# A change to a kernel

A Trainium2 kernel in raw Bass. Each change is traced through the code before it is run; then its result is given, and at the end why.

## The inputs

From the reference program:

~~~python
D_MODEL = 1024
BATCH = 1
SEQ = 256
DEPTH = 2
N_META = 16
RWKV_HEAD_DIM = 64
RWKV_WIDTH = D_MODEL // 4
RWKV_HEADS = RWKV_WIDTH // RWKV_HEAD_DIM
DECAY_LORA = 32
AAA_LORA = 32
GATE_LORA = 64
DIFF_QK_DIM = 64
DIFF_V_DIM = 2 * DIFF_QK_DIM
DIFF_WIDTH = D_MODEL // 2
DIFF_HEADS = DIFF_WIDTH // DIFF_V_DIM
CONV_WIDTH = D_MODEL - RWKV_WIDTH - DIFF_WIDTH
CONV_K = 3
ROPE_THETA = 500000.0
ROPE_DIM = DIFF_QK_DIM // 4
Q_BLOCK = 128
D_FF = 2816
N_EXPERTS = 8
TOP_K = 2
MOE_BLOCK = 256
N_DENSE = (DEPTH + 1) // 2
N_MOE = DEPTH // 2
NORM_EPS = 1e-6
RWKV_GN_EPS = 64e-5
SUBLN_EPS = 1e-5
NEG_INF = -1e30
RWKV_COLS = 3 * RWKV_WIDTH + DECAY_LORA + AAA_LORA + GATE_LORA
DIFF_COLS = 2 * DIFF_HEADS * 2 * DIFF_QK_DIM + DIFF_HEADS * DIFF_V_DIM
CONV_COLS = 3 * CONV_WIDTH
IN_COLS = RWKV_COLS + DIFF_COLS + CONV_COLS
kernel_name = "hymba_rwkv7_diffattn_shortconv_moe"
~~~

The reference program's inputs, by name, type and shape:

~~~text
x: float32 [1, 256, 1024]
meta_tokens: float32 [16, 1024]
mix_norm_g: float32 [2, 1024]
w_in: float32 [2, 1024, 3200]
tm_mu: float32 [2, 896]
tm_w0: float32 [2, 256]
tm_w_decay_up: float32 [2, 32, 256]
tm_a0: float32 [2, 256]
tm_w_a_up: float32 [2, 32, 256]
tm_w_g_up: float32 [2, 64, 256]
tm_k_k: float32 [2, 256]
tm_k_a: float32 [2, 256]
tm_r_k: float32 [2, 4, 64]
tm_gn_g: float32 [2, 256]
tm_gn_b: float32 [2, 256]
da_q_norm_g: float32 [2, 64]
da_k_norm_g: float32 [2, 64]
da_lambda_q1: float32 [2, 64]
da_lambda_k1: float32 [2, 64]
da_lambda_q2: float32 [2, 64]
da_lambda_k2: float32 [2, 64]
da_subln_g: float32 [2, 128]
sc_conv_w: float32 [2, 3, 256]
w_out: float32 [2, 1024, 1024]
ffn_norm_g: float32 [2, 1024]
ffn_w_gate: float32 [1, 1024, 2816]
ffn_w_up: float32 [1, 1024, 2816]
ffn_w_down: float32 [1, 2816, 1024]
router_w: float32 [1, 1024, 8]
moe_w_gate: float32 [1, 8, 1024, 2816]
moe_w_up: float32 [1, 8, 1024, 2816]
moe_w_down: float32 [1, 8, 2816, 1024]
~~~

## The kernel

This version passes the check below. Parts that the changes do not touch are left out, as marked.

~~~python
import math
from contextlib import ExitStack
from types import SimpleNamespace
import numpy as np
import concourse.bass as bass
from concourse import mybir
F32 = mybir.dt.float32
I32 = mybir.dt.int32
U32 = mybir.dt.uint32
ALU = mybir.AluOpType
ACT = mybir.ActivationFunctionType
AXX = mybir.AxisListType.X
P = 128
D = 1024
DC = D // P
SEQ = 256
META = 16
T = SEQ + META
TILES = [(0, 128), (128, 128), (256, 16)]
DEPTH = 2
HR, NR = 4, 64
RW = HR * NR
HD, DK = 4, 64
FF = 2816
FC = FF // P
NE = 8
TOPK = 2
IN_COLS = 3200
NCH = IN_COLS // P
RWKV_CH, Q_CH, K_CH, V_CH, BG_CH, CG_CH, U_CH = 0, 7, 11, 15, 19, 21, 23
LAM_INIT = [0.8 - 0.6 * math.exp(-0.3 * i) for i in range(DEPTH)]
NORM_EPS, GN_EPS, SUB_EPS = 1e-6, 64e-5, 1e-5
CH = 32
NCHUNK = -(-T // CH)
E_HALF = math.exp(-0.5)
CAP = 96
MAXO = (T * TOPK) // CAP
NIT = NE + MAXO + 1
NFLAG = NE * (-(-T // CAP) - 1)
SMALL_RING = 5
BIG_RING = 14
SLOT = 2048
PIECE = 2 * P
ROWS = 48
(MIXG, FFNG, MU, W0, A0, KK, KA, RK, GNG, GNB, QG, KG, SUBG, CONV, LAMQ, LAMK) = (
    0, 8, 16, 23, 25, 27, 29, 31, 33, 35, 37, 38, 39, 40, 46, 47)
CONSTS = ["ident", "ones", "blk", "rope", "m16t", "m16", "moff", "m32s", "m32i", "causal", "tri"]
WIDE = ["cos", "sin", "reset", "iota"]
# ... lines 49 to 79 left out
def build(nc, A, out):
    ctx = ExitStack()
    with ctx:
        def sb(name, shape, dt=F32):
            return ctx.enter_context(nc.sbuf_tensor(name, shape, dt))
        def sems(*names):
            return SimpleNamespace(**{n: ctx.enter_context(nc.semaphore(n)) for n in names})
        ps = ctx.enter_context(nc.psum_tensor("ps", [P, 8, 512], F32))
# ... lines 88 to 95 left out
        C = SimpleNamespace(**{n: cst[:, P * k:P * k + P] for k, n in enumerate(CONSTS)})
        o = P * len(CONSTS)
        cosT, sinT, resetT = (cst[:, o + k * T:o + (k + 1) * T] for k in range(3))
        iotaT = cst[:, o + 3 * T:o + 3 * T + wide]
        minus_half = sb("minus_half", [P, 1])
        msT = sb("msT", [P, 4 * T])
        rsT = sb("rsT", [P, 4 * T])
        small = sb("small", [P, 64])
        ARENA = 33250
        arena = sb("arena", [P, ARENA])
        used = [0]
        def carve(*shape):
            n = int(np.prod(shape))
            v = arena[:, used[0]:used[0] + n]
            used[0] += n
            assert used[0] <= ARENA, used[0]
            if len(shape) == 1:
                return v
            names = "abcd"[:len(shape)]
            return v.rearrange(f"p ({' '.join(names)}) -> p {' '.join(names)}",
                               **{n: s for n, s in zip(names, shape)})
# ... lines 117 to 164 left out
        def slot(s):
            return ring_small[:, s, :] if s < SMALL_RING else big[:, s - SMALL_RING, :]
        w_in, w_out = A["w_in"], A["w_out"]
        def cols_piece(w, n0, n):
            return w[:, n0:n0 + n].rearrange("(c p) n -> p c n", p=P)
        def rows_piece(w, r0):
            return w[r0:r0 + PIECE, :].rearrange("(c p) n -> p c n", p=P)
        def mixer_loads(l):
            for n0 in range(0, IN_COLS, PIECE):
                n = min(PIECE, IN_COLS - n0)
                yield cols_piece(w_in[l], n0, n), DC * n
            for n0 in range(0, D, PIECE):
                yield cols_piece(w_out[l], n0, PIECE), SLOT
        def ffn_loads(g, u, d):
            for s in range(FF // PIECE):
                yield cols_piece(g, s * PIECE, PIECE), SLOT
                yield cols_piece(u, s * PIECE, PIECE), SLOT
            for s in range(FF // PIECE):
                yield rows_piece(d, s * PIECE), SLOT
        MIXN, FFNN = -(-IN_COLS // PIECE) + D // PIECE, 3 * FF // PIECE
        STATIC = 2 * MIXN + FFNN
        slot_of, prior, filled = [], [], [0] * BIG_RING
# ... lines 187 to 207 left out
        loaded = [ctx.enter_context(nc.semaphore(f"piece_in_slot{s}")) for s in range(BIG_RING)]
        S = sems(
            "consts_in", "params_in", "x_in", "lora_w_in", "out_stored", "router_in",
            "minus_half_set", "pads_zero", "vcol_mm", "vcol_ready", "vhalf_ready", "dve_chain", "pool_chain",
            "x_mm", "h_ready", "sq_ready", "nsum_mm", "ms_ready", "rs_ready", "hn_ready",
            "pieces_used", "proj_mm", "proj_act", "proj_dve",
            "shift_d", "hx_ready", "lora_act", "lora_sig", "lora_mm", "lora_out",
            "decay_ready", "exp_ready", "kk_sq", "kk_mm", "bonus_pre", "bonus_mm", "til_ready",
# ... lines 216 to 229 left out
        def vc(l, k, n=1):
            return vcol[:, l * ROWS + k:l * ROWS + k + n]
        def bc(ap, n):
            return ap.unsqueeze(1).broadcast_to([ap.shape[0], n, ap.shape[1]])
        def tail(ap, n):
            return ap.unsqueeze(len(ap.shape)).broadcast_to(list(ap.shape) + [n])
        def cur(c0, n=1):
            return projT[:, c0:c0 + n, 2:T + 2]
        def prev(c0, k, n=1):
            return projT[:, c0:c0 + n, 2 - k:T + 2 - k]
        def lvl(per_tile, l, i):
            return (2 * per_tile[0] + per_tile[1]) * l + per_tile[0] * i
        LVM, LVA, LVD = (11, 8), (6, 5), (5, 3)
        NORMS = 7
        @block.sync
        def _(sp):
            sp.dma_start(cst[:], A["consts"]).then_inc(S.consts_in, 16)
            sp.dma_start(xTok[0:META, 0, :], A["meta_tokens"]).then_inc(S.x_in, 16)
            sp.dma_start(xTok[META:P, 0, :], A["x"][0, 0:P - META, :]).then_inc(S.x_in, 16)
            sp.dma_start(xTok[:, 1, :], A["x"][0, P - META:2 * P - META, :]).then_inc(S.x_in, 16)
            sp.dma_start(xTok[0:META, 2, :], A["x"][0, 2 * P - META:SEQ, :]).then_inc(S.x_in, 16)
            k = 0
            for stage in (mixer_loads(0),
                          ffn_loads(A["ffn_w_gate"][0], A["ffn_w_up"][0], A["ffn_w_down"][0]),
                          mixer_loads(1)):
                for src, width in stage:
                    s = slot_of[k]
                    if prior[k] is not None:
                        sp.wait_ge(S.pieces_used, prior[k] + 1)
                    if MIXN <= k < MIXN + FFNN and SMALL_RING <= s:
                        sp.wait_ge(S.h_ready, 2 * DC)
                    dst = slot(s)[:, 0:width].rearrange("p (c n) -> p c n", c=src.shape[1])
                    sp.dma_start(dst, src).then_inc(loaded[s], 16)
                    k += 1
            def item_loads(i, expert):
                pieces = ffn_loads(*(A[n][0, expert] for n in ("moe_w_gate", "moe_w_up", "moe_w_down")))
                for j, (src, width) in enumerate(pieces):
                    sp.wait_ge(S.pieces_used, i * FFNN + (STATIC + item_prior[j] + 1))
                    if j == SMALL_RING:
                        sp.wait_ge(S.h_ready, 4 * DC)
                    dst = slot(j % BIG_RING).rearrange("p (c n) -> p c n", c=src.shape[1])
                    sp.dma_start(dst, src).then_inc(loaded[j % BIG_RING], 16)
            with sp.Fori(0, NE) as i:
                item_loads(i, i)
            sp.wait_ge(S.table_ready, 1)
            n_items = sp.value_load(ntab[0:1, 0:1], min_val=NE, max_val=NE + MAXO)
            with sp.If(n_items > NE):
                with sp.Fori(NE, n_items) as i:
                    expert = sp.value_load(tab[0:1, 0, bass.ds(i, 1)], min_val=0, max_val=NE - 1)
                    item_loads(i, expert)
            for i, (dst, rows) in enumerate(((out[0, 0:P - META, :], (META, P)),
                                             (out[0, P - META:2 * P - META, :], (0, P)),
                                             (out[0, 2 * P - META:SEQ, :], (0, META)))):
                sp.wait_ge(S.out_act, i + 1)
                sp.wait_ge(S.out_dve, i + 1)
                sp.dma_start(dst, xTok[rows[0]:rows[1], i, :]).then_inc(S.out_stored, 16)
            sp.wait_ge(S.out_stored, 48)
        @block.gpsimd
        def _(pool):
            done = [0]
            def step(ins):
                done[0] += 1
                ins.then_inc(S.pool_chain, 1)
                pool.wait_ge(S.pool_chain, done[0])
            step(pool.memset(minus_half[:], -0.5))
            def inverse_root(k, n):
                pool.wait_ge(S.ms_ready, k)
                pool.tensor_tensor(rsT[:, 0:n], msT[:, 0:n], minus_half[:, 0:1].to_broadcast([P, n]),
                                   ALU.pow).then_inc(S.rs_ready, 1)
            for l in range(DEPTH):
                k = NORMS * l
                inverse_root(k + 1, T)
                pool.memset(projT[:, :, 0:2], 0.0).then_inc(S.pads_zero, 1)
                pool.wait_ge(S.pads_zero, l + 1)
                pool.wait_ge(S.proj_act, 13 * l + 4)
                pool.wait_ge(S.proj_dve, 12 * l + 3)
                pool.tensor_tensor(sqT[:, 0:7, :], prev(RWKV_CH, 1, 7), cur(RWKV_CH, 7),
                                   ALU.subtract).then_inc(S.shift_d, 1)
                inverse_root(k + 2, 2 * T)
                pool.wait_ge(S.proj_act, 13 * l + 13)
                pool.wait_ge(S.proj_dve, 12 * l + 12)
                step(pool.tensor_tensor(cur(CG_CH, 2), cur(CG_CH, 2), cur(U_CH, 2), ALU.mult))
                for j in range(3):
                    for c in range(2):
                        ins = pool.tensor_scalar((cvT if j else oT[:, 6:8, :])[:, c, :], prev(CG_CH + c, 2 - j)[:, 0, :],
                                                 vc(l, CONV + 2 * j + c), None, ALU.mult)
                        if c == 1:
                            step(ins)
                    if j:
                        step(pool.tensor_tensor(oT[:, 6:8, :], oT[:, 6:8, :], cvT, ALU.add))
                pool.tensor_tensor(oT[:, 6:8, :], oT[:, 6:8, :], cur(BG_CH, 2), ALU.mult).then_inc(S.oc_ready, 1)
                inverse_root(k + 3, 2 * T)
                for c in range(2):
                    pool.wait_ge(S.qg_ready, 8 * l + 4 * c + 4)
                    pool.tensor_tensor(cur(Q_CH + 4 * c, 4), hnT[:, 4 * c:4 * c + 4, :], bc(cosT, 4),
                                       ALU.mult).then_inc(S.qcos_ready, 1)
                inverse_root(k + 4, 4 * T)
                inverse_root(k + 5, 4 * T)
                inverse_root(k + 6, 4 * T)
                inverse_root(k + 7, T)
        @block.scalar
        def _(act):
            n_par = 0
            for l in range(DEPTH):
                b = l * ROWS
                def chunks(v):
                    return v.rearrange("(c p) -> c p", p=P)
# ... lines 337 to 351 left out
                                  A[name][l:l + 1, :]).then_inc(S.params_in, 16)
                    n_par += 1
            assert n_par == N_PARAMS
            act.wait_ge(S.lam_mm, 2)
            act.activation(small[:, 2:4], ps[:, 0, 0:2], ACT.Exp).then_inc(S.lam_exp, 1)
            act.activation(small[:, 4:6], ps[:, 1, 0:2], ACT.Exp).then_inc(S.lam_exp, 1)
            def squares(idx):
                for k in range(2):
                    act.wait_ge(S.h_ready, DC * idx + 4 * (k + 1))
                    act.activation(sqT[:, 4 * k:4 * k + 4, :], hT[:, 4 * k:4 * k + 4, :],
                                   ACT.Square).then_inc(S.sq_ready, 1)
            def rwkv_lora(l):
                act.wait_ge(S.hx_ready, 7 * l + 1)
                act.activation(lora[0:32, :], hxT[0:32, 6, :], ACT.Tanh).then_inc(S.lora_act, 1)
                act.activation(lora[64:128, :], hxT[64:128, 6, :], ACT.Tanh, scale=0.5).then_inc(S.lora_act, 1)
                act.activation(lora[32:64, :], hxT[32:64, 6, :], ACT.Copy).then_inc(S.lora_act, 1)
            def rwkv_lora_out(l):
                act.wait_ge(S.vhalf_ready, DEPTH)
                for k, dst in ((0, eT), (1, aT)):
                    act.wait_ge(S.lora_mm, 3 * l + k + 1)
                    for p in range(2):
                        act.activation(dst[:, p, :], ps[:, 2 + 2 * k + p, 0:T], ACT.Tanh, scale=0.5,
                                       bias=vhalf[:, l, 2 * k + p:2 * k + p + 1]).then_inc(S.lora_out, 1)
                act.wait_ge(S.lora_mm, 3 * l + 3)
                act.activation(gT, ps[:, 6:8, 0:T], ACT.Copy).then_inc(S.lora_out, 1)
            def rwkv_exp(l):
                act.wait_ge(S.decay_ready, l + 1)
                act.activation(PtT, cumT, ACT.Exp, scale=-1.0).then_inc(S.exp_ready, 1)
                act.activation(AtT, AtT, ACT.Exp, scale=-1.0).then_inc(S.exp_ready, 1)
                act.activation(KtT, cumT, ACT.Exp).then_inc(S.exp_ready, 1)
                act.activation(KhT[:, :, 0:256], KhT[:, :, 0:256], ACT.Exp).then_inc(S.exp_ready, 1)
            def rwkv_tok(l):
                k = 0
                for i, (t0, n) in enumerate(TILES):
                    for bank, dst in ((2, tokAV), (3, tokBK))[:2 if i < 2 else 1]:
                        k += 1
                        act.wait_ge(S.tok_mm, 5 * l + k)
                        act.activation(dst[0:n, i], ps[0:n, bank, :].rearrange("p (a b) -> p a b", a=2),
                                       ACT.Copy).then_inc(S.tok_ready, 1)
            def rwkv_levels(l, i):
                t0, n = TILES[i]
                g = 3 * l + i
                at = lvl(LVM, l, i)
                def copy(dst, bank, need):
                    act.wait_ge(S.lvl_mm, at + need)
                    act.activation(dst[0:n, :, 0:n], ps[0:n, bank, :].rearrange("p (h t) -> p h t", h=4)[:, :, 0:n],
                                   ACT.Copy).then_inc(S.lvl_act, 1)
                copy(mt2, 4, 1)
                copy(m2, 5, 2)
                act.wait_ge(S.q1_ready, g + 1)
                copy(mt16, 4, 4)
                copy(m16, 5, 5)
                copy(m2, 5, 7)
                if i < 2:
                    copy(mt2, 4, 9)
                act.wait_ge(S.wt_mm, 3 * g + 1)
                act.activation(wT[:, :, t0:t0 + n], ps[:, 4, 0:256].rearrange("p (a t) -> p a t", a=2)[:, :, 0:n],
                               ACT.Copy).then_inc(S.wt_act, 1)
                act.wait_ge(S.wt_mm, 3 * g + 3)
                act.activation(zTok[0:n, i], ps[0:n, 6, 0:256], ACT.Copy).then_inc(S.wt_act, 1)
            def group_norm(l):
                act.wait_ge(S.y_mm, l + 1)
                act.activation(eT[0:64], ps[0:64, 4:8:2, 0:T], ACT.Copy).then_inc(S.y_sb, 1)
                act.activation(eT[64:128], ps[64:128, 5:8:2, 0:T], ACT.Copy).then_inc(S.y_sb, 1)
                act.wait_ge(S.gn_cent, l + 1)
                act.activation(cumT, eT, ACT.Square).then_inc(S.gn_sq, 1)
            def attention(l):
                for k in range(2):
                    act.activation(sqT[:, 4 * k:4 * k + 4, :], cur(Q_CH + 4 * k, 4), ACT.Square).then_inc(S.qk_sq, 1)
                for k, g in ((0, QG), (1, KG)):
                    for c in range(4):
                        act.activation(hnT[:, 4 * k + c, :], cur(Q_CH + 4 * k + c)[:, 0, :], ACT.Copy,
                                       scale=vc(l, g)).then_inc(S.qg_ready, 1)
                for i, (t0, n) in enumerate(TILES):
                    act.wait_ge(S.vt_mm, 3 * l + i + 1)
                    act.activation(vTok[0:n, i], ps[0:n, 6, :], ACT.Copy).then_inc(S.vt_ready, 1)
                for u in range(12):
                    h, i = u // 3, u % 3
                    t0, n = TILES[i]
                    b, m = u % 2, t0 + n
                    act.wait_ge(S.mx_ready, 12 * l + u + 1)
                    for c in range(2):
                        act.activation(prob[0:n, b, c, 0:m], ps[0:n, 2 * b + c, 0:m], ACT.Exp, scale=DK ** -0.5,
                                       bias=stat[0:n, b, c:c + 1],
                                       accum_out=stat[0:n, b, 2 + c:3 + c]).then_inc(S.p_ready, 1)
                    if i == 0 and h:
                        output(l, h - 1)
                output(l, 3)
            def output(l, h):
                act.wait_ge(S.o_mm, 4 * l + h + 1)
                act.activation(oat[:, h, :], ps[:, 7, 0:T], ACT.Copy).then_inc(S.o_sb, 1)
                act.wait_ge(S.o_sb, 4 * l + h + 1)
                act.activation(sqT[:, h, :], oat[:, h, :], ACT.Square).then_inc(S.osq_ready, 1)
            def silu(f, n, need):
                act.wait_ge(S.gu_mm, need)
                act.activation(sg[:, f % 2, 0:n], ps[:, f % 2, 0:n], ACT.Silu).then_inc(S.silu_ready, 1)
            for l in range(DEPTH):
                act.wait_ge(S.h_ready, DC * (2 * l + 1))
                act.dma_start(lora_w[0:32, :], A["tm_w_decay_up"][l]).then_inc(S.lora_w_in, 16)
                act.dma_start(lora_w[32:64, :], A["tm_w_a_up"][l]).then_inc(S.lora_w_in, 16)
                act.dma_start(lora_w[64:128, :], A["tm_w_g_up"][l]).then_inc(S.lora_w_in, 16)
                squares(2 * l)
                for n in range(0, NCH, 2):
                    act.wait_ge(S.proj_mm, NCH * l + n + 1)
                    act.activation(projT[:, n, 2:T + 2], ps[:, 0, 0:T], ACT.Copy).then_inc(S.proj_act, 1)
                    if n == 6:
                        rwkv_lora(l)
                    if n == 10:
                        rwkv_lora_out(l)
                    if n == 16:
                        rwkv_exp(l)
                rwkv_tok(l)
                for i in range(3):
                    rwkv_levels(l, i)
                group_norm(l)
                attention(l)
                squares(2 * l + 1)
                if l == 0:
                    for f in range(FC):
                        silu(f, T, f + 1)
            act.wait_ge(S.hn_ready, 4 * DC)
            act.dma_start(router, A["router_w"][0].rearrange("(c p) e -> p c e", p=P)).then_inc(S.router_in, 16)
            for k in range(0, 6, 2):
# ... lines 475 to 484 left out
            with act.Fori(0, n_items) as i:
# ... lines 486 to 492 left out
                act.wait_ge(S.down_mm, 2 * i + DC + 1)
                act.activation(yE[0:CAP, 0:512], ps[0:CAP, 4, :], ACT.Copy).then_inc(S.y_act, 1)
            for i, (t0, n) in enumerate(TILES):
                act.wait_ge(S.out_mm, 2 * i + 1)
                act.activation(xTok[0:n, i, 0:512], ps[0:n, 2 * (i % 2), :], ACT.Copy).then_inc(S.out_act, 1)
        @block.vector
        def _(dve):
            done = [0]
            def step(ins):
                done[0] += 1
                ins.then_inc(S.dve_chain, 1)
                dve.wait_ge(S.dve_chain, done[0])
            def mean_square(k, banks, n, scale, eps, op0=ALU.mult, op1=ALU.add):
                dve.tensor_scalar(msT[:, 0:n * T].rearrange("p (c t) -> p c t", c=n), ps[:, banks:banks + n, 0:T],
                                  scale, eps, op0, op1).then_inc(S.ms_ready, 1)
            def rs(n):
                return rsT[:, 0:n * T].rearrange("p (c t) -> p c t", c=n)
            def norm(idx, g):
                l = idx // 2
                dve.wait_ge(S.nsum_mm, idx + 1)
                mean_square(0, 7, 1, 1.0 / D, NORM_EPS)
                dve.wait_ge(S.rs_ready, NORMS * l + (1 if idx % 2 == 0 else 7))
                for c in range(DC):
                    dve.scalar_tensor_tensor(out=hnT[:, c, :], in0=hT[:, c, :], scalar=vc(l, g + c), in1=rsT[:, 0:T],
                                             op0=ALU.mult, op1=ALU.mult).then_inc(S.hn_ready, 1)
            def hx(l, c):
                dve.scalar_tensor_tensor(out=hxT[:, c, :], in0=sqT[:, c, :], scalar=vc(l, MU + c),
                                         in1=cur(c)[:, 0, :], op0=ALU.mult, op1=ALU.add).then_inc(S.hx_ready, 1)
            R, K, V = hxT[:, 0:2, :], hxT[:, 2:4, :], hxT[:, 4:6, :]
            def prep(l, n):
# ... lines 523 to 525 left out
                if n == 7:
# ... lines 527 to 529 left out
                    dve.tensor_scalar(lora[64:128, :], lora[64:128, :], 0.5, 0.5, ALU.mult,
                                      ALU.add).then_inc(S.lora_sig, 1)
                if n == 9:
                    for c in (0, 1, 4, 5):
# ... lines 534 to 551 left out
                if n == 15:
                    for p in range(2):
                        step(dve.tensor_scalar(bT[:, p, :], aT[:, p, :], -1.0, vc(l, KA + p), ALU.add, ALU.mult))
                    step(dve.scalar_tensor_tensor(out=K, in0=bT, scalar=1.0, in1=K, op0=ALU.add, op1=ALU.mult))
                    dve.wait_ge(S.kk_mm, l + 1)
                    mean_square(0, 2, 2, 1e-24, None, ALU.max, ALU.bypass)
                if n == 17:
                    for p in range(2):
                        ins = dve.scalar_tensor_tensor(out=bonusT[:, p, :], in0=R[:, p, :], scalar=vc(l, RK + p),
                                                       in1=K[:, p, :], op0=ALU.mult, op1=ALU.mult)
                    ins.then_inc(S.bonus_pre, 1)
                    dve.wait_ge(S.rs_ready, NORMS * l + 2)
                    step(dve.tensor_tensor(kkT, kkT, rs(2), ALU.mult))
                    step(dve.tensor_tensor(bT, kkT, aT, ALU.mult))
                if n == 19:
# ... lines 567 to 581 left out
            def quad(bank, n):
                return ps[0:n, bank, :].rearrange("p (h t) -> p h t", h=4)[:, :, 0:n]
            def masked(dst, bank, mask, n):
                for q in range(2):
                    ins = dve.tensor_tensor(dst[0:n, q::2, 0:n],
                                            ps[0:n, bank + q, 0:256].rearrange("p (a t) -> p a t", a=2)[:, :, 0:n],
                                            bc(mask[0:n, 0:n], 2), ALU.mult)
                ins.then_inc(S.mat_ev, 1)
            def matrices(l, i):
# ... lines 591 to 599 left out
                dve.tensor_tensor(qm[0:n, :, 0:n], mt16[0:n, :, 0:n], bc(C.ident[0:n, 0:n], 4),
                                  ALU.add).then_inc(S.q1_ready, 1)
                dve.wait_ge(S.mat_mm, at + 3)
                masked(ntm, 6, C.m32s, n)
# ... lines 604 to 608 left out
                def add_to_q(need, have):
                    dve.wait_ge(S.lvl_mm, lm + need)
                    if have:
                        dve.wait_ge(S.lvl_dve, ld + have)
                    dve.tensor_tensor(qm[0:n, :, 0:n], quad(6, n), qm[0:n, :, 0:n], ALU.add).then_inc(S.lvl_dve, 1)
                add_to_q(3, 0)
                add_to_q(6, 1)
# ... lines 616 to 622 left out
            def chain(l):
                dve.wait_ge(S.wt_act, 6 * l + 6)
                for c in range(NCHUNK):
# ... lines 626 to 642 left out
                    else:
                        step(dve.tensor_tensor(pst, stT[:, c], tail(PtT[:, :, CH * c + CH - 1], NR), ALU.mult))
                        dve.wait_ge(S.st_mm, 8 * l + c + 1)
                        dve.tensor_tensor(stT[:, c + 1], new, pst, ALU.add).then_inc(S.st_ready, 1)
                    dve.wait_ge(S.st_ready, 8 * l + c + 1)
            def group_norm(l):
                dve.wait_ge(S.gn_mm, 2 * l + 1)
                dve.scalar_tensor_tensor(out=eT, in0=ps[:, 0:2, 0:T], scalar=-1.0 / NR, in1=eT, op0=ALU.mult,
                                         op1=ALU.add).then_inc(S.gn_cent, 1)
                dve.wait_ge(S.gn_mm, 2 * l + 2)
                mean_square(0, 2, 2, 1.0 / NR, GN_EPS)
                dve.wait_ge(S.rs_ready, NORMS * l + 3)
                step(dve.tensor_tensor(eT, eT, rs(2), ALU.mult))
                for p in range(2):
                    step(dve.tensor_scalar(eT[:, p, :], eT[:, p, :], vc(l, GNG + p), vc(l, GNB + p), ALU.mult, ALU.add))
                step(dve.tensor_tensor(eT, eT, bonusT, ALU.add))
                dve.tensor_tensor(oT[:, 0:2, :], eT, gT, ALU.mult).then_inc(S.oa_ready, 1)
            def qk_norm_rope(l):
                for k in range(2):
                    x = cur(Q_CH + 4 * k, 4)
                    y = hnT[:, 4 * k:4 * k + 4, :]
                    dve.wait_ge(S.qk_mm, 2 * l + k + 1)
                    mean_square(0, 4 * k, 4, 1.0 / DK, NORM_EPS)
                    dve.wait_ge(S.rot_mm, 2 * l + k + 1)
                    dve.wait_ge(S.qcos_ready, 2 * l + k + 1)
                    step(dve.tensor_tensor(y, ps[:, 4 * k:4 * k + 4, 0:T], bc(sinT, 4), ALU.mult))
                    step(dve.tensor_tensor(x, x, y, ALU.add))
                    dve.wait_ge(S.rs_ready, NORMS * l + 4 + k)
                    dve.tensor_tensor(x, x, rs(4), ALU.mult).then_inc(S.qk_ready, 1)
            def softmax(l):
                def maxima(u):
                    i = u % 3
                    t0, n = TILES[i]
                    b, m = u % 2, t0 + n
                    dve.wait_ge(S.sc_mm, 12 * l + u + 1)
                    step(dve.tensor_reduce(stat[0:n, b, 4:6], ps[0:n, 2 * b:2 * b + 2, 0:m], AXX, ALU.max))
                    dve.tensor_scalar(stat[0:n, b, 0:2], stat[0:n, b, 4:6], -DK ** -0.5, None,
                                      ALU.mult).then_inc(S.mx_ready, 1)
                def difference(u):
                    i = u % 3
                    t0, n = TILES[i]
                    b, m = u % 2, t0 + n
                    dve.wait_ge(S.p_ready, 24 * l + 2 * u + 2)
                    step(dve.reciprocal(stat[0:n, b, 2:4], stat[0:n, b, 2:4]))
                    step(dve.tensor_scalar(stat[0:n, b, 3:4], stat[0:n, b, 3:4], small[0:n, 6 + l:7 + l], None, ALU.mult))
                    step(dve.tensor_scalar(scaled[0:n, 0:m], prob[0:n, b, 1, 0:m], stat[0:n, b, 3:4], None, ALU.mult))
                    if u >= 2:
                        dve.wait_ge(S.pt_mm, 12 * l + u - 1)
                    dve.scalar_tensor_tensor(out=pd[0:n, b, 0:m], in0=prob[0:n, b, 0, 0:m], scalar=stat[0:n, b, 2:3],
                                             in1=scaled[0:n, 0:m], op0=ALU.mult,
                                             op1=ALU.subtract).then_inc(S.pd_ready, 1)
                def turned(u):
                    h, i = u // 3, u % 3
                    t0, n = TILES[i]
                    dve.wait_ge(S.pt_mm, 12 * l + u + 1)
                    if i == 0 and h >= 2:
                        dve.wait_ge(S.o_mm, 4 * l + h - 1)
                    w = min(i + 1, 2)
                    ins = dve.tensor_copy(pT[:, h % 2, 0:w, t0:t0 + n],
                                          ps[:, 6, :].rearrange("p (k t) -> p k t", t=P)[:, 0:w, 0:n])
                    if i == 2:
                        ins = dve.tensor_copy(pT[0:n, h % 2, 2, t0:t0 + n], ps[0:n, 6, 2 * P:2 * P + n])
                    ins.then_inc(S.pt_ready, 1)
                for u in range(14):
                    if u < 12:
                        maxima(u)
                    if 1 <= u < 13:
                        difference(u - 1)
                    if u >= 2:
                        turned(u - 2)
                dve.wait_ge(S.ob_mm, l + 1)
                mean_square(0, 0, 4, 1.0 / P, SUB_EPS)
                dve.wait_ge(S.rs_ready, NORMS * l + 6)
                dve.scalar_tensor_tensor(out=oT[:, 2:6, :], in0=oat, scalar=small[:, 8 + l:9 + l], in1=rs(4),
                                         op0=ALU.mult, op1=ALU.mult).then_inc(S.ob_ready, 1)
            def hidden(f, n, need):
                dve.wait_ge(S.silu_ready, need)
                dve.tensor_tensor(hid[:, f, 0:n], ps[:, 2 + f % 2, 0:n], sg[:, f % 2, 0:n],
                                  ALU.mult).then_inc(S.hid_ready, 1)
            for c in range(DC):
                dve.wait_ge(S.x_mm, c + 1)
                dve.tensor_copy(hT[:, c, :], ps[:, c % 2, 0:T]).then_inc(S.h_ready, 1)
            dve.wait_ge(S.vcol_mm, 1)
            dve.tensor_copy(vcol[:], ps[:, 2, 0:DEPTH * ROWS]).then_inc(S.vcol_ready, 1)
            dve.wait_ge(S.vcol_ready, 1)
            for l in range(DEPTH):
                dve.tensor_scalar(vhalf[:, l, :], vc(l, W0, 4), 0.5, None, ALU.mult).then_inc(S.vhalf_ready, 1)
                dve.tensor_scalar(small[:, 8 + l:9 + l], vc(l, SUBG), 1.0 - LAM_INIT[l], None, ALU.mult)
                dve.tensor_tensor(small[:, l:l + 1], vc(l, LAMQ), vc(l, LAMK), ALU.mult).then_inc(S.lam_prod, 1)
# ... lines 732 to 735 left out
            for l in range(DEPTH):
# ... lines 737 to 747 left out
                for c in range(DC):
                    dve.wait_ge(S.wout_mm, DC * l + c + 1)
                    dve.tensor_tensor(hT[:, c, :], ps[:, c % 2, 0:T], hT[:, c, :], ALU.add).then_inc(S.h_ready, 1)
                norm(2 * l + 1, FFNG)
                if l == 0:
# ... lines 753 to 801 left out
            def one_hot(k):
                e = dve.value_load(tab[0:1, 0, bass.ds(k, 1)], min_val=0, max_val=NE - 1)
                first = dve.value_load(tab[0:1, 1, bass.ds(k, 1)], min_val=0, max_val=wide - CAP)
                for i, (t0, n) in enumerate(TILES):
                    slots = iotaT[0:n, bass.ds(first, CAP)]
                    place = posx[0:n, i, bass.ds(e, 1)]
                    dve.tensor_scalar(oneh[0:n, i, :], slots, place, None, ALU.is_equal)
                    ins = dve.tensor_scalar(gateh[0:n, i, :], slots, place, gates[0:n, i, bass.ds(e, 1)],
                                            ALU.is_equal, ALU.mult)
                ins.then_inc(S.oneh_ready, 1)
# ... lines 812 to 830 left out
        def _(pe):
            mm = pe.matmul
            used_pieces = [0]
            def group(out, pairs, start=True, stop=True, **kw):
                pairs = list(pairs)
                for k, (a, b) in enumerate(pairs):
                    ins = mm(out, a, b, start=start and k == 0, stop=stop and k == len(pairs) - 1, **kw)
                return ins
            def piece_view(k, n):
                return slot(slot_of[k])[:, 0:DC * n].rearrange("p (c n) -> p c n", c=DC)
            def norm_sum(idx):
                for c in range(DC):
                    if c % 4 == 0:
                        pe.wait_ge(S.sq_ready, 2 * idx + c // 4 + 1)
                    ins = mm(ps[:, 7, 0:T], C.ones, sqT[:, c, :], start=c == 0, stop=c == DC - 1)
                ins.then_inc(S.nsum_mm, 1)
# ... lines 847 to 865 left out
            def rwkv_lora(l):
                pe.wait_ge(S.lora_w_in, 48 * (l + 1))
                pe.wait_ge(S.lora_act, 3 * l + 3)
                pe.wait_ge(S.lora_sig, l + 1)
                for k, (a, b) in enumerate(((0, 32), (32, 64), (64, 128))):
                    for p in range(2):
                        ins = mm(ps[:, 2 + 2 * k + p, 0:T], lora_w[a:b, P * p:P * p + P], lora[a:b, :],
                                 start=True, stop=True)
                    ins.then_inc(S.lora_mm, 1)
            def head_sums(bank, x, signal):
                for p in range(x.shape[1]):
                    ins = mm(ps[:, bank + p, 0:T], C.blk, x[:, p, :], start=True, stop=True)
                ins.then_inc(signal, 1)
            def token_rows(l):
                V = hxT[:, 4:6, :]
# ... lines 881 to 897 left out
                def products(bank, x, y):
                    for p in range(2):
                        for q in range(2):
                            ins = mm(ps[0:n, bank + q, P * p:P * p + n], x[64 * q:64 * q + 64, p, t0:t0 + n],
                                     y[64 * q:64 * q + 64, p, t0:t0 + n], start=True, stop=True)
                    ins.then_inc(S.mat_mm, 1)
                def quad(bank, x, y):
                    for h in range(4):
                        ins = mm(ps[0:n, bank, P * h:P * h + n], x[0:n, h, 0:n], y[0:n, h, 0:n], start=True, stop=True)
                    ins.then_inc(S.lvl_mm, 1)
# ... lines 908 to 1000 left out
            def attention(l):
# ... lines 1002 to 1013 left out
                    head_sums(4 * k, sqT[:, 4 * k:4 * k + 4, :], S.qk_mm)
                for k in range(2):
                    pe.wait_ge(S.qg_ready, 8 * l + 4 * k + 4)
                    pe.wait_ge(S.ms_ready, NORMS * l + 4 + k)
                    for c in range(4):
                        ins = mm(ps[:, 4 * k + c, 0:T], C.rope, hnT[:, 4 * k + c, :], start=True, stop=True)
                    ins.then_inc(S.rot_mm, 1)
# ... lines 1021 to 1033 left out
                def turn(u):
                    h, i = u // 3, u % 3
                    t0, n = TILES[i]
                    pe.wait_ge(S.pd_ready, 12 * l + u + 1)
                    if u:
                        pe.wait_ge(S.pt_ready, 12 * l + u)
                    for k in range(i + 1):
                        k0, kn = TILES[k]
                        ins = pe.transpose(ps[0:kn, 6, P * k:P * k + n], pd[0:n, u % 2, k0:k0 + kn], C.ident[0:n, 0:n])
                    ins.then_inc(S.pt_mm, 1)
                def values(h):
                    pe.wait_ge(S.pt_ready, 12 * l + 3 * h + 3)
                    if h:
                        pe.wait_ge(S.o_sb, 4 * l + h)
                    for k, (k0, kn) in enumerate(TILES):
                        ins = mm(ps[:, 7, k0:T], vTok[0:kn, k, P * h:P * h + P], pT[0:kn, h % 2, k, k0:T],
                                 start=k == 0, stop=k == 2, skip_group_check=True)
                    ins.then_inc(S.o_mm, 1)
# ... lines 1052 to 1115 left out
            for l in range(DEPTH):
# ... lines 1117 to 1138 left out
                if l == 0:
                    def piece(j):
                        k = MIXN + j
                        return slot(slot_of[k]), loaded[slot_of[k]], 16 * load_value[k]
# ... lines 1143 to 1158 left out
                    pe.sem_inc(S.pieces_used, 1)
            pe.wait_ge(S.hn_ready, 4 * DC)
            pe.wait_ge(S.router_in, 16)
            for i, (t0, n) in enumerate(TILES):
# ... lines 1163 to 1182 left out
            with pe.Fori(0, n_items) as it:
                def piece(j):
                    s = j % BIG_RING
                    return slot(s), loaded[s], it * (16 * per_item[s]) + 16 * (filled[s] + j // BIG_RING + 1)
                pe.wait_ge(S.oneh_ready, it + 1)
                pe.wait_ge(S.h_item, DC * it)
                for c in range(DC):
                    ins = group(ps[:, 6 + c // 4, CAP * (c % 4):CAP * (c % 4) + CAP],
                                ((hnTok[0:n, i, P * c:P * c + P], oneh[0:n, i, :])
                                 for i, (t0, n) in enumerate(TILES)))
                    if c % 4 == 3:
                        ins.then_inc(S.gather_mm, 1)
                pe.wait_ge(S.y_act, it)
                for i, (t0, n) in enumerate(TILES):
                    ins = pe.transpose(ps[0:CAP, 4, t0:t0 + n], gateh[0:n, i, :], C.ident[0:n, 0:n])
                ins.then_inc(S.gt_mm, 1)
                def ready(z, c):
                    if z == 0 and c == 0:
                        pe.wait_ge(S.xe_act, it + 1)
                    if z == 0 and c == 4:
                        pe.wait_ge(S.xe_dve, it + 1)
                gate_up(xe, CAP, it * FC + FC, piece, ready)
                pe.wait_ge(S.gt_ready, it + 1)
                for f in range(FC):
                    w, is_in, in_value = piece(FC + f // 2)
# ... lines 1208 to 1210 left out
                    if f == 0:
                        pe.wait_ge(S.hid_ready, it * FC + (2 * FC - 2))
                    if f == FC - 2:
                        pe.wait_ge(S.hid_ready, it * FC + 2 * FC)
                    for z in range(2):
                        ins = mm(ps[0:CAP, 4 + z, :], hid[:, f, 0:CAP], w[:, f % 2, 512 * z:512 * z + 512],
# ... lines 1217 to 1219 left out
                    if f % 2 and f < FC - 1:
                        ins.then_inc(S.pieces_used, 1)
                pe.wait_ge(S.down_mm, 2 * it + (DC + 2))
                pe.sem_inc(S.pieces_used, 1)
                for c in range(DC):
                    if c == 0:
                        pe.wait_ge(S.y_act, it + 1)
                    if c == 4:
                        pe.wait_ge(S.y_dve, it + 1)
                    if c >= 2:
                        pe.wait_ge(S.h_item, DC * it + (c - 1))
                    mm(ps[:, 6 + c % 2, 0:T], yE[0:CAP, P * c:P * c + P], gateT[0:CAP, :],
                       start=True, stop=True).then_inc(S.scat_mm, 1)
            pe.wait_ge(S.h_item, DC * n_items)
            for i, (t0, n) in enumerate(TILES):
                if i == 2:
                    pe.wait_ge(S.out_act, 1)
# ... lines 1237 to 1242 left out
N_PARAMS = DEPTH * 20
_OUT = (1, SEQ, D)
def kernel(**inputs):
# ... lines 1246 to 1249 left out
    for name, value in list(inputs.items()) + [("consts", constants())]:
        a = np.ascontiguousarray(value)
        arrays[f"in_{name}"] = a
        A[name] = nc.dram_tensor(f"in_{name}", a.shape, mybir.dt.from_np(a.dtype), kind="ExternalInput").ap()
    out = nc.dram_tensor("out_0", _OUT, F32, kind="ExternalOutput").ap()
# ... lines 1255 to 1258 left out
~~~

## The check

Each version is built for the chip and then run in the instruction-level simulator with its race detector on. The run must end, and the outputs must be finite and agree with the reference within bounds. A version can fail by a data race, a semaphore race, a deadlock, NaN or inf, wrong values, a read of memory that it has not written, or a refusal by the build. The simulator fills memory that was never written with NaN and refuses most reads of bytes that still belong to an earlier tile.

## Change 1, to the kernel above

~~~diff
--- before.py
+++ after.py
@@ -97,7 +97,7 @@
         o = P * len(CONSTS)
         cosT, sinT, resetT = (cst[:, o + k * T:o + (k + 1) * T] for k in range(3))
         iotaT = cst[:, o + 3 * T:o + 3 * T + wide]
-        minus_half = sb("minus_half", [P, 1])
+        epsT = sb("epsT", [P, 3])
         msT = sb("msT", [P, 4 * T])
         rsT = sb("rsT", [P, 4 * T])
         small = sb("small", [P, 64])
@@ -208,8 +208,8 @@
         loaded = [ctx.enter_context(nc.semaphore(f"piece_in_slot{s}")) for s in range(BIG_RING)]
         S = sems(
             "consts_in", "params_in", "x_in", "lora_w_in", "out_stored", "router_in",
-            "minus_half_set", "pads_zero", "vcol_mm", "vcol_ready", "vhalf_ready", "dve_chain", "pool_chain",
-            "x_mm", "h_ready", "sq_ready", "nsum_mm", "ms_ready", "rs_ready", "hn_ready",
+            "eps_set", "pads_zero", "vcol_mm", "vcol_ready", "vhalf_ready", "dve_chain", "pool_chain",
+            "x_mm", "h_ready", "sq_ready", "nsum_mm", "root_ready", "kk_max", "rs_ready", "hn_ready",
             "pieces_used", "proj_mm", "proj_act", "proj_dve",
             "shift_d", "hx_ready", "lora_act", "lora_sig", "lora_mm", "lora_out",
             "decay_ready", "exp_ready", "kk_sq", "kk_mm", "bonus_pre", "bonus_mm", "til_ready",
@@ -291,21 +291,16 @@
                 done[0] += 1
                 ins.then_inc(S.pool_chain, 1)
                 pool.wait_ge(S.pool_chain, done[0])
-            step(pool.memset(minus_half[:], -0.5))
-            def inverse_root(k, n):
-                pool.wait_ge(S.ms_ready, k)
-                pool.tensor_tensor(rsT[:, 0:n], msT[:, 0:n], minus_half[:, 0:1].to_broadcast([P, n]),
-                                   ALU.pow).then_inc(S.rs_ready, 1)
+            for k, eps in enumerate((NORM_EPS, GN_EPS, SUB_EPS)):
+                step(pool.memset(epsT[:, k:k + 1], eps))
+            pool.sem_inc(S.eps_set, 1)
             for l in range(DEPTH):
-                k = NORMS * l
-                inverse_root(k + 1, T)
                 pool.memset(projT[:, :, 0:2], 0.0).then_inc(S.pads_zero, 1)
                 pool.wait_ge(S.pads_zero, l + 1)
                 pool.wait_ge(S.proj_act, 13 * l + 4)
                 pool.wait_ge(S.proj_dve, 12 * l + 3)
                 pool.tensor_tensor(sqT[:, 0:7, :], prev(RWKV_CH, 1, 7), cur(RWKV_CH, 7),
                                    ALU.subtract).then_inc(S.shift_d, 1)
-                inverse_root(k + 2, 2 * T)
                 pool.wait_ge(S.proj_act, 13 * l + 13)
                 pool.wait_ge(S.proj_dve, 12 * l + 12)
                 step(pool.tensor_tensor(cur(CG_CH, 2), cur(CG_CH, 2), cur(U_CH, 2), ALU.mult))
@@ -318,15 +313,10 @@
                     if j:
                         step(pool.tensor_tensor(oT[:, 6:8, :], oT[:, 6:8, :], cvT, ALU.add))
                 pool.tensor_tensor(oT[:, 6:8, :], oT[:, 6:8, :], cur(BG_CH, 2), ALU.mult).then_inc(S.oc_ready, 1)
-                inverse_root(k + 3, 2 * T)
                 for c in range(2):
                     pool.wait_ge(S.qg_ready, 8 * l + 4 * c + 4)
                     pool.tensor_tensor(cur(Q_CH + 4 * c, 4), hnT[:, 4 * c:4 * c + 4, :], bc(cosT, 4),
                                        ALU.mult).then_inc(S.qcos_ready, 1)
-                inverse_root(k + 4, 4 * T)
-                inverse_root(k + 5, 4 * T)
-                inverse_root(k + 6, 4 * T)
-                inverse_root(k + 7, T)
         @block.scalar
         def _(act):
             n_par = 0
@@ -360,6 +350,12 @@
                     act.wait_ge(S.h_ready, DC * idx + 4 * (k + 1))
                     act.activation(sqT[:, 4 * k:4 * k + 4, :], hT[:, 4 * k:4 * k + 4, :],
                                    ACT.Square).then_inc(S.sq_ready, 1)
+            def root(banks, n, scale, eps):
+                act.activation(msT[:, 0:n * T].rearrange("p (c t) -> p c t", c=n), ps[:, banks:banks + n, 0:T],
+                               ACT.Sqrt, scale=scale, bias=epsT[:, eps:eps + 1]).then_inc(S.root_ready, 1)
+            def norm_root(idx):
+                act.wait_ge(S.nsum_mm, idx + 1)
+                root(7, 1, 1.0 / D, 0)
             def rwkv_lora(l):
                 act.wait_ge(S.hx_ready, 7 * l + 1)
                 act.activation(lora[0:32, :], hxT[0:32, 6, :], ACT.Tanh).then_inc(S.lora_act, 1)
@@ -415,6 +411,8 @@
                 act.activation(eT[64:128], ps[64:128, 5:8:2, 0:T], ACT.Copy).then_inc(S.y_sb, 1)
                 act.wait_ge(S.gn_cent, l + 1)
                 act.activation(cumT, eT, ACT.Square).then_inc(S.gn_sq, 1)
+                act.wait_ge(S.gn_mm, 2 * l + 2)
+                root(2, 2, 1.0 / NR, 1)
             def attention(l):
                 for k in range(2):
                     act.activation(sqT[:, 4 * k:4 * k + 4, :], cur(Q_CH + 4 * k, 4), ACT.Square).then_inc(S.qk_sq, 1)
@@ -425,6 +423,10 @@
                 for i, (t0, n) in enumerate(TILES):
                     act.wait_ge(S.vt_mm, 3 * l + i + 1)
                     act.activation(vTok[0:n, i], ps[0:n, 6, :], ACT.Copy).then_inc(S.vt_ready, 1)
+                for k in range(2):
+                    act.wait_ge(S.qk_mm, 2 * l + k + 1)
+                    act.wait_ge(S.rs_ready, NORMS * l + 3 + k)
+                    root(4 * k, 4, 1.0 / DK, 0)
                 for u in range(12):
                     h, i = u // 3, u % 3
                     t0, n = TILES[i]
@@ -437,6 +439,8 @@
                     if i == 0 and h:
                         output(l, h - 1)
                 output(l, 3)
+                act.wait_ge(S.ob_mm, l + 1)
+                root(0, 4, 1.0 / P, 2)
             def output(l, h):
                 act.wait_ge(S.o_mm, 4 * l + h + 1)
                 act.activation(oat[:, h, :], ps[:, 7, 0:T], ACT.Copy).then_inc(S.o_sb, 1)
@@ -451,6 +455,7 @@
                 act.dma_start(lora_w[32:64, :], A["tm_w_a_up"][l]).then_inc(S.lora_w_in, 16)
                 act.dma_start(lora_w[64:128, :], A["tm_w_g_up"][l]).then_inc(S.lora_w_in, 16)
                 squares(2 * l)
+                norm_root(2 * l)
                 for n in range(0, NCH, 2):
                     act.wait_ge(S.proj_mm, NCH * l + n + 1)
                     act.activation(projT[:, n, 2:T + 2], ps[:, 0, 0:T], ACT.Copy).then_inc(S.proj_act, 1)
@@ -460,12 +465,15 @@
                         rwkv_lora_out(l)
                     if n == 16:
                         rwkv_exp(l)
+                        act.wait_ge(S.kk_max, l + 1)
+                        act.activation(msT[:, 0:2 * T], msT[:, 0:2 * T], ACT.Sqrt).then_inc(S.root_ready, 1)
                 rwkv_tok(l)
                 for i in range(3):
                     rwkv_levels(l, i)
                 group_norm(l)
                 attention(l)
                 squares(2 * l + 1)
+                norm_root(2 * l + 1)
                 if l == 0:
                     for f in range(FC):
                         silu(f, T, f + 1)
@@ -502,16 +510,15 @@
                 done[0] += 1
                 ins.then_inc(S.dve_chain, 1)
                 dve.wait_ge(S.dve_chain, done[0])
-            def mean_square(k, banks, n, scale, eps, op0=ALU.mult, op1=ALU.add):
-                dve.tensor_scalar(msT[:, 0:n * T].rearrange("p (c t) -> p c t", c=n), ps[:, banks:banks + n, 0:T],
-                                  scale, eps, op0, op1).then_inc(S.ms_ready, 1)
+            def inverse(k, n):
+                dve.wait_ge(S.root_ready, k)
+                dve.reciprocal(rsT[:, 0:n * T], msT[:, 0:n * T]).then_inc(S.rs_ready, 1)
+                dve.wait_ge(S.rs_ready, k)
             def rs(n):
                 return rsT[:, 0:n * T].rearrange("p (c t) -> p c t", c=n)
             def norm(idx, g):
                 l = idx // 2
-                dve.wait_ge(S.nsum_mm, idx + 1)
-                mean_square(0, 7, 1, 1.0 / D, NORM_EPS)
-                dve.wait_ge(S.rs_ready, NORMS * l + (1 if idx % 2 == 0 else 7))
+                inverse(NORMS * l + (1 if idx % 2 == 0 else 7), 1)
                 for c in range(DC):
                     dve.scalar_tensor_tensor(out=hnT[:, c, :], in0=hT[:, c, :], scalar=vc(l, g + c), in1=rsT[:, 0:T],
                                              op0=ALU.mult, op1=ALU.mult).then_inc(S.hn_ready, 1)
@@ -554,13 +561,14 @@
                         step(dve.tensor_scalar(bT[:, p, :], aT[:, p, :], -1.0, vc(l, KA + p), ALU.add, ALU.mult))
                     step(dve.scalar_tensor_tensor(out=K, in0=bT, scalar=1.0, in1=K, op0=ALU.add, op1=ALU.mult))
                     dve.wait_ge(S.kk_mm, l + 1)
-                    mean_square(0, 2, 2, 1e-24, None, ALU.max, ALU.bypass)
+                    dve.tensor_scalar(msT[:, 0:2 * T].rearrange("p (c t) -> p c t", c=2), ps[:, 2:4, 0:T], 1e-24, None,
+                                      ALU.max).then_inc(S.kk_max, 1)
                 if n == 17:
                     for p in range(2):
                         ins = dve.scalar_tensor_tensor(out=bonusT[:, p, :], in0=R[:, p, :], scalar=vc(l, RK + p),
                                                        in1=K[:, p, :], op0=ALU.mult, op1=ALU.mult)
                     ins.then_inc(S.bonus_pre, 1)
-                    dve.wait_ge(S.rs_ready, NORMS * l + 2)
+                    inverse(NORMS * l + 2, 2)
                     step(dve.tensor_tensor(kkT, kkT, rs(2), ALU.mult))
                     step(dve.tensor_tensor(bT, kkT, aT, ALU.mult))
                 if n == 19:
@@ -649,9 +657,7 @@
                 dve.wait_ge(S.gn_mm, 2 * l + 1)
                 dve.scalar_tensor_tensor(out=eT, in0=ps[:, 0:2, 0:T], scalar=-1.0 / NR, in1=eT, op0=ALU.mult,
                                          op1=ALU.add).then_inc(S.gn_cent, 1)
-                dve.wait_ge(S.gn_mm, 2 * l + 2)
-                mean_square(0, 2, 2, 1.0 / NR, GN_EPS)
-                dve.wait_ge(S.rs_ready, NORMS * l + 3)
+                inverse(NORMS * l + 3, 2)
                 step(dve.tensor_tensor(eT, eT, rs(2), ALU.mult))
                 for p in range(2):
                     step(dve.tensor_scalar(eT[:, p, :], eT[:, p, :], vc(l, GNG + p), vc(l, GNB + p), ALU.mult, ALU.add))
@@ -661,13 +667,11 @@
                 for k in range(2):
                     x = cur(Q_CH + 4 * k, 4)
                     y = hnT[:, 4 * k:4 * k + 4, :]
-                    dve.wait_ge(S.qk_mm, 2 * l + k + 1)
-                    mean_square(0, 4 * k, 4, 1.0 / DK, NORM_EPS)
                     dve.wait_ge(S.rot_mm, 2 * l + k + 1)
                     dve.wait_ge(S.qcos_ready, 2 * l + k + 1)
                     step(dve.tensor_tensor(y, ps[:, 4 * k:4 * k + 4, 0:T], bc(sinT, 4), ALU.mult))
                     step(dve.tensor_tensor(x, x, y, ALU.add))
-                    dve.wait_ge(S.rs_ready, NORMS * l + 4 + k)
+                    inverse(NORMS * l + 4 + k, 4)
                     dve.tensor_tensor(x, x, rs(4), ALU.mult).then_inc(S.qk_ready, 1)
             def softmax(l):
                 def maxima(u):
@@ -710,9 +714,7 @@
                         difference(u - 1)
                     if u >= 2:
                         turned(u - 2)
-                dve.wait_ge(S.ob_mm, l + 1)
-                mean_square(0, 0, 4, 1.0 / P, SUB_EPS)
-                dve.wait_ge(S.rs_ready, NORMS * l + 6)
+                inverse(NORMS * l + 6, 4)
                 dve.scalar_tensor_tensor(out=oT[:, 2:6, :], in0=oat, scalar=small[:, 8 + l:9 + l], in1=rs(4),
                                          op0=ALU.mult, op1=ALU.mult).then_inc(S.ob_ready, 1)
             def hidden(f, n, need):
@@ -1014,7 +1016,7 @@
                     head_sums(4 * k, sqT[:, 4 * k:4 * k + 4, :], S.qk_mm)
                 for k in range(2):
                     pe.wait_ge(S.qg_ready, 8 * l + 4 * k + 4)
-                    pe.wait_ge(S.ms_ready, NORMS * l + 4 + k)
+                    pe.wait_ge(S.root_ready, NORMS * l + 4 + k)
                     for c in range(4):
                         ins = mm(ps[:, 4 * k + c, 0:T], C.rope, hnT[:, 4 * k + c, :], start=True, stop=True)
                     ins.then_inc(S.rot_mm, 1)
@@ -1185,14 +1187,12 @@
                     s = j % BIG_RING
                     return slot(s), loaded[s], it * (16 * per_item[s]) + 16 * (filled[s] + j // BIG_RING + 1)
                 pe.wait_ge(S.oneh_ready, it + 1)
-                pe.wait_ge(S.h_item, DC * it)
                 for c in range(DC):
                     ins = group(ps[:, 6 + c // 4, CAP * (c % 4):CAP * (c % 4) + CAP],
                                 ((hnTok[0:n, i, P * c:P * c + P], oneh[0:n, i, :])
                                  for i, (t0, n) in enumerate(TILES)))
                     if c % 4 == 3:
                         ins.then_inc(S.gather_mm, 1)
-                pe.wait_ge(S.y_act, it)
                 for i, (t0, n) in enumerate(TILES):
                     ins = pe.transpose(ps[0:CAP, 4, t0:t0 + n], gateh[0:n, i, :], C.ident[0:n, 0:n])
                 ins.then_inc(S.gt_mm, 1)
@@ -1230,7 +1230,7 @@
                         pe.wait_ge(S.h_item, DC * it + (c - 1))
                     mm(ps[:, 6 + c % 2, 0:T], yE[0:CAP, P * c:P * c + P], gateT[0:CAP, :],
                        start=True, stop=True).then_inc(S.scat_mm, 1)
-            pe.wait_ge(S.h_item, DC * n_items)
+                pe.wait_ge(S.h_item, DC * it + DC)
             for i, (t0, n) in enumerate(TILES):
                 if i == 2:
                     pe.wait_ge(S.out_act, 1)
~~~

### Trace

1. The hunks in diff order.
- `minus_half` [P,1] becomes `epsT` [P,3].
- Semaphore names: `minus_half_set` becomes `eps_set`, `ms_ready` becomes `root_ready`, and `kk_max` is new.
- Pool: three memsets of `epsT` and `pool.sem_inc(S.eps_set, 1)`. All seven `inverse_root` calls per layer go, with their `ms_ready` waits.
- ACT: `root` and `norm_root` are new. They read PSUM bank 7, banks 2-3, 0-3 or 4-7, write `msT` and increment `root_ready`. An in-place Sqrt of `msT` is added at n == 16.
- DVE: `mean_square` becomes `inverse`, a reciprocal from `msT` to `rsT`. The kk maximum increments `kk_max`.
- PE: the rope wait moves to `root_ready`. In the item loop, `h_item >= DC*it` and `y_act >= it` go from the head, and `h_item >= DC*it + DC` comes at the end of the trip. The wait after the loop goes.

2. Operands. Sqrt takes an fp32 PSUM input and an SBUF output, which ScalarE may do. The bias is a [128,1] SBUF pointer, which ACTIVATE accepts. The reciprocal is SBUF to SBUF on VectorE. The build has nothing new to object to here; SBUF growth is 8 bytes per partition.

3. Counts of `root_ready` in layer 0. The increments in ACT order are norm_root(0) = 1, kk Sqrt = 2, group norm = 3, q = 4, k = 5, subln = 6, norm_root(1) = 7. DVE calls `inverse` with 1, 2, 3, 4, 5, 6, 7. Layer 1 adds NORMS = 7, giving 8 to 14 on both sides. Each `inverse` raises `rs_ready` by one and waits for the same number. The counts agree.

4. Can a new `root` overwrite `msT` while DVE still reads it? Root 3 comes after ACT waits `gn_cent`, which DVE issues after `rs_ready >= 2`. Root 4 waits `rs_ready >= 3` and root 5 waits `rs_ready >= 4`. Root 6 follows `mx_ready` waits, issued by DVE after inverse 5. Root 7 follows `h_ready` waits, after inverse 6. The kk maximum is DVE's own write, after `rs_ready >= 1`, and the ACT Sqrt waits `kk_max`. All of these are ordered.

5. Does the attention part deadlock? ACT root 4 needs `qk_mm` 1 and `rs_ready` 3; PE rope for k = 0 needs `root_ready` 4; DVE then does sine, add and inverse 4. ACT root 5 needs `rs_ready` 4, and PE rope for k = 1 needs `root_ready` 5. This runs forward, provided that the `vt_mm` transposes precede the rope matmuls, since ACT now copies `vTok` before the roots. Those PE lines are left out. The printed lines show no cycle.

6. The kk part. ACT at n == 16 runs `rwkv_exp`, then waits `kk_max` l + 1. DVE raises it in `prep` at 15 and blocks in `inverse` at 17. If `decay_ready` comes no later than 15, ACT proceeds. Its line is left out, so nothing is settled against it.

7. Pool lost waits. `sqT[:, 0:7]` was guarded by `ms_ready`, so that PE had finished the norm sums. Now Pool waits `proj_act >= 13*l + 4`. ACT reaches that after norm_root, which waited `nsum_mm`. In layer 0 that is value 4, in layer 1 value 17. The old reads are covered. The `projT` pads are read by Pool's `prev` only, each core on the partitions it also writes.

8. The item loop. At trip 0, PE ends with `h_item >= 8`; at trip 1, 16; at trip 8, 72. So the next gather into banks 6 and 7 comes after DVE has added the last scatter. Bank 4 of trip `it` was read by ACT's `yE` copy, and PE waited `y_act >= it` at c == 0 in the previous trip (trip 0: 0, no wait needed). The removed waits are implied. After the last trip `h_item` is 8 * n_items, the same as the removed wait.

9. Who orders `epsT`? It is written by `step(pool.memset(epsT[:, k:k + 1], eps))`, followed by `pool.sem_inc(S.eps_set, 1)`. It is read by `bias=epsT[:, eps:eps + 1]` in `root`, on ACT. Is there a wait on `eps_set`? The printed code has none. The name is new, and unchanged left-out lines cannot use a name that did not exist before the change.

10. Does another chain carry the order to the first read? The first read is `norm_root(0)` with column 0. ACT before it waits `lam_mm`, `h_ready` 8 (DVE copies of PE's `x_mm`), then `nsum_mm` 1 (PE, after ACT's own `sq_ready`). These printed sources are SP loads, PE, DVE and ACT; none waits on Pool. Pool's next signals are `pads_zero`, waited in the printed code only by Pool itself, and `shift_d`, which needs `proj_act >= 4`, later than norm_root(0); Pool's others, `oc_ready` and `qcos_ready`, come after `shift_d`. `pool_chain` is waited only by Pool. So no printed edge joins the memset of column 0 to that read.

11. Do the other columns share this? `epsT` column 1 is read in group norm, after `hx_ready`, which presumably rests on `shift_d` (its wait is in left-out lines), issued after all three memsets. Column 2 is later still. The exposed access is the first read, of NORM_EPS. The old `minus_half` was written and read by Pool itself, so it needed no cross-engine edge.

12. What would show? The memset is Pool's first work, while ACT reaches the Sqrt only after the loads and many matmuls, so its value is very likely there and finite. The Trainium skill's architecture page states that the engines run their own streams and synchronise only through semaphores, and that unsynchronised access to the same memory is a hazard. A write by Pool and a read by ACT with no semaphore path is what the race detector reports, whatever the timing.

13. Weighing. The unordered `epsT` read exists on every schedule and comes at the first norm, ahead of the rope and kk waits with their unseen lines. A hang in steps 5 or 6 is only possible and would come later. The forecast is a data race between the Pool memset of `epsT` and ACT's first Sqrt.

Verdict before the run: it fails with a data race (chance of passing: 6 in 100).

### Result

The version failed with a data race.

~~~text
RaceCondition: Single-core race (core 0)
READ(epsT) without proper synchronization with prior op WRITE(epsT) which is Pool instruction #5, but this READ is only synchronized with Pool instructions through #4.
Prior Instruction I-688 :  PL Memset out=[dt.float32@epsT_set:[[3, 128], [1, 1]]] mode=Const constant=897988541  update:S[pool_chain]++1
Current Instruction I-803 : ACT Activation wait:S[nsum_mm]>=1 out=[dt.float32@msT_set:[[1088, 128], [1, 272]]] in=[dt.float32@ps_set+3584:[[4096, 128], [1, 272]], dt.float32@epsT_set:[[3, 128], [1, 1]], 0.0009765625, 0] func=ActivationFunctionType.Sqrt  update:S[root_ready]++1
  F
~~~

## Trying a fix

Steps 9 and 10 found it: Pool instruction #5, I-688, writes `epsT`, and ACT's I-803 waits only `nsum_mm` >= 1. ACT must wait `eps_set`. Pool's layer-1 pad memset also lost its norm wait; `projT` likely shares space with FFN data, so `root_ready` restores it.

~~~diff
--- before.py
+++ after.py
@@ -296,4 +296,5 @@
             pool.sem_inc(S.eps_set, 1)
             for l in range(DEPTH):
+                pool.wait_ge(S.root_ready, NORMS * l + 1)
                 pool.memset(projT[:, :, 0:2], 0.0).then_inc(S.pads_zero, 1)
                 pool.wait_ge(S.pads_zero, l + 1)
@@ -346,4 +347,5 @@
             act.activation(small[:, 2:4], ps[:, 0, 0:2], ACT.Exp).then_inc(S.lam_exp, 1)
             act.activation(small[:, 4:6], ps[:, 1, 0:2], ACT.Exp).then_inc(S.lam_exp, 1)
+            act.wait_ge(S.eps_set, 1)
             def squares(idx):
                 for k in range(2):
~~~

`eps_set` rises after the `pool_chain` waits for all three memsets, so ACT's one wait covers every `epsT` column. The wait for `root_ready` 1 or 8 holds each pad memset behind that layer's norm sum; ACT's next increment follows in its own order. Neither wait closes a printed cycle. Left-out lines for `decay_ready` and `vt_mm` could still hide a hang or PSUM race, but the likely order favours a pass. Chance of passing: 81 in 100.

The patched version passed the check.

The run confirms that the patched version passes; it was not run on a chip. The `eps_set` wait cures the `epsT` race and gives up only ACT's freedom to go on to the `lora_w` loads and `squares` before Pool's three `epsT` memsets have finished. The `root_ready` wait restores an order the kernel had and gives up the early pad memset in both layers. That `projT` shares space with FFN data is a guess at left-out lines; no run tested that hunk alone.

## Why change 1 failed

The rule is that a write on one engine and a read on another need a semaphore path from the write's completion to the read. `pool.sem_inc(S.eps_set, 1)` raised a semaphore that nothing waited on, so it ordered nothing. In the passing kernel Pool both wrote and read `minus_half`, with the `pool_chain` wait between. A stale value on a chip is improbable, since Pool writes early and ACT reads after loads and matmuls; not run.

The trace in hindsight. Steps 9 and 10 decided it, and the message confirms both.

Step 7 is incomplete. It closes the pads on who reads them, but the removed `ms_ready` wait also held back layer 1's `projT` memset. After the change the last wait on another engine before that memset is `qg_ready` 8 of layer 0. The patched version adds a wait for `root_ready` 8 there, likely needed because other data shares those bytes in between; the layout is left out and the message does not touch it.

Steps 5, 6 and 11 leaned on left-out lines. The patched version, which keeps the rope, kk and `vTok` order, settles the deadlock doubts of 5 and 6 for the simulator.

To carry over. When a computation moves to another engine, follow each constant it reads back to its writer and find a wait on the reading engine's path; a semaphore that is raised but never waited on orders nothing. List also what each removed wait held back besides its own instruction.
